# A change to a kernel

A Trainium2 kernel in raw Bass. Each change is traced through the code before it is run; then its result is given, and at the end why.

## The inputs

From the reference program:

~~~python
D_MODEL = 1024
BATCH = 1
SEQ = 1024
DEPTH = 1
GRID_W = 64
EPS = 1e-6
SSD_HEADS = 16
SSD_HEADDIM = 64
D_SSD = SSD_HEADS * SSD_HEADDIM
SSD_GROUPS = 4
SSD_HPG = SSD_HEADS // SSD_GROUPS
SSD_STATE = 128
SSD_CHUNK = 128
CONV_W = 5
D_XBC = D_SSD + 2 * SSD_GROUPS * SSD_STATE
NA_HEADS = 16
NA_HEADDIM = 64
D_NA = NA_HEADS * NA_HEADDIM
NA_KH = 8
NA_KW = 16
NA_QB = 16
NA_KB = NA_QB + NA_KW
PEER_HEADS = 8
PEER_NKEYS = 128
PEER_EXPERTS = PEER_NKEYS * PEER_NKEYS
PEER_TOPK = 16
PEER_DKEY = 256
PEER_DHALF = PEER_DKEY // 2
PEER_CHUNK = 128
IN_SIZES = (D_SSD, D_XBC, SSD_HEADS, SSD_HEADS, 3 * D_NA, D_MODEL, D_MODEL)
D_IN = sum(IN_SIZES)
IN_OFFSETS = [int(o) for o in np.cumsum(IN_SIZES)[:-1]]
kernel_name = "hybrid_ssd_natten_peer_block"
_drawn_inputs = setup_inputs
def setup_inputs(seed: int = 0) -> dict:
    key = jax.random.key(seed)
    ks = jax.random.split(key, 32)
    f32 = jnp.float32
    nrm = lambda k, shape, s: jax.random.normal(k, shape, f32) * s
    dt0 = jnp.exp(jax.random.uniform(ks[8], (DEPTH, 2, SSD_HEADS), f32) * (np.log(0.1) - np.log(0.001)) + np.log(0.001))
    dt_bias = dt0 + jnp.log(-jnp.expm1(-dt0))
    a_log = jnp.log(jax.random.uniform(ks[9], (DEPTH, 2, SSD_HEADS), f32, 1.0, 16.0))
    return {
        "x": nrm(ks[0], (BATCH, SEQ, D_MODEL), 1.0),
        "c": nrm(ks[1], (BATCH, D_MODEL), 1.0),
        "w_ada": nrm(ks[2], (DEPTH, D_MODEL, 6 * D_MODEL), D_MODEL ** -0.5),
        "b_ada": nrm(ks[3], (DEPTH, 6 * D_MODEL), 0.01),
        "norm1_g": 1.0 + nrm(ks[4], (DEPTH, D_MODEL), 0.05),
        "w_in": nrm(ks[5], (DEPTH, D_MODEL, D_IN), D_MODEL ** -0.5),
        "conv_w": nrm(ks[6], (DEPTH, CONV_W, D_XBC), CONV_W ** -0.5),
        "conv_b": nrm(ks[7], (DEPTH, D_XBC), 0.01),
        "dt_bias_f": dt_bias[:, 0],
        "dt_bias_b": dt_bias[:, 1],
        "a_log_f": a_log[:, 0],
        "a_log_b": a_log[:, 1],
        "d_skip": 1.0 + nrm(ks[10], (DEPTH, SSD_HEADS), 0.1),
        "ssd_norm_g": 1.0 + nrm(ks[11], (DEPTH, D_SSD), 0.05),
        "w_ssd_br": nrm(ks[12], (DEPTH, D_SSD, D_MODEL), D_SSD ** -0.5),
        "na_rpb": nrm(ks[13], (DEPTH, NA_HEADS, 2 * NA_KH - 1, 2 * NA_KW - 1), 0.1),
        "w_na_br": nrm(ks[14], (DEPTH, D_NA, D_MODEL), D_NA ** -0.5),
        "w_out": nrm(ks[15], (DEPTH, D_MODEL, D_MODEL), D_MODEL ** -0.5),
        "norm2_g": 1.0 + nrm(ks[16], (DEPTH, D_MODEL), 0.05),
        "peer_wq": nrm(ks[17], (DEPTH, D_MODEL, PEER_HEADS * PEER_DKEY), D_MODEL ** -0.5),
        "peer_keys": nrm(ks[18], (DEPTH, 2, PEER_NKEYS, PEER_DHALF), PEER_DHALF ** -0.5),
        "peer_u": nrm(ks[19], (DEPTH, PEER_EXPERTS, D_MODEL), D_MODEL ** -0.5),
        "peer_v": nrm(ks[20], (DEPTH, PEER_EXPERTS, D_MODEL), PEER_HEADS ** -0.5),
        "final_g": 1.0 + nrm(ks[21], (D_MODEL,), 0.05),
    }
def setup_inputs(seed=0):
    import zlib
    import numpy as np
    out = dict(_drawn_inputs(seed))
    spreads = {}
    factors = {'b_ada': 3.12, 'conv_b': 6.682, 'd_skip': 4.704, 'ssd_norm_g': 2.842, 'na_rpb': 4.343}
    for name, (base, spread) in spreads.items():
        noise = np.random.default_rng([zlib.crc32(name.encode()), seed]).standard_normal(out[name].shape)
        drawn = base * np.exp(spread * noise) if base else spread * noise
        out[name] = __import__('jax').numpy.asarray(drawn.astype(out[name].dtype))
    for name, factor in factors.items():
        out[name] = (out[name] * factor).astype(out[name].dtype)
    return out
~~~

## The kernel

This version passes the check below. Parts that the changes do not touch are left out, as marked.

~~~python
import numpy as np
import concourse.bass as bass
from concourse import mybir
from contextlib import ExitStack
P = 128
SEQ, DM = 1024, 1024
TT = SEQ // P
KD = DM // P
HALF = 512
GRID_W, GRID_H = 64, SEQ // 64
EPS = 1e-6
SSD_HEADS, HEADDIM, GROUPS, HPG, STATE = 16, 64, 4, 4, 128
CONV_W = 5
D_XBC = DM + 2 * GROUPS * STATE
XBC_BLOCKS = D_XBC // P
NA_HEADS, NA_KH, NA_KW = 16, 8, 16
PAIRS = NA_HEADS // 2
COL_Z, COL_XBC = 0, DM
COL_DT = COL_XBC + D_XBC
COL_QKV = COL_DT + 2 * SSD_HEADS
COL_GATES = COL_QKV + 3 * DM
MODS = 6 * DM
BIAS_ROWS, BIAS_COLS = 17, 128
BIAS_PAD = 48
PAD_ROWS = (BIAS_ROWS + 1) // 2
SLOTS = 16
MASKED = -1.0e30
PEER_HEADS, NKEYS, TOPK, DHALF = 8, 128, 16, 128
QW = PEER_HEADS * 2 * DHALF
PICKS = PEER_HEADS * TOPK
LOWEST = -3.0e38
def build_program(nc, a, out):
    f32, f32r = mybir.dt.float32, mybir.dt.float32r
    def scratch(name, shape):
        return nc.dram_tensor(name, shape, f32).ap()
    mod_scr = scratch("mod_scr", [MODS])
# ... lines 37 to 42 left out
    with top:
        def opener(ctx):
            def sb(name, shape, dt=f32):
                return ctx.enter_context(nc.sbuf_tensor(name, shape, dt))
            return sb
        def banks(ctx, name, n):
            return ctx.enter_context(nc.psum_tensor(name, [P, n * HALF], f32))
        stored = nc.alloc_semaphore(name="out_stored")
        held = []
        def sem(name):
            held.append(nc.alloc_semaphore(name=name))
            return held[-1]
        def retire_semaphores():
            nc.clear_and_free_semaphores(held)
            nc.all_engine_barrier()
            held.clear()
# ... lines 59 to 61 left out
        with mid:
# ... lines 63 to 68 left out
            X = sbm("X", [P, TT, DM])
            y_rstd = sbm("y_rstd", [P, TT])
            scan = ExitStack()
            with scan:
                sbs = opener(scan)
                BT = sbs("BT", [P, GROUPS, SEQ])
                CT = sbs("CT", [P, GROUPS, SEQ])
# ... lines 76 to 91 left out
def stage_condition(nc, a, opener, banks, sem, consts, xs, whole, n1, cT, mod_scr):
    ALU, ACT = mybir.AluOpType, mybir.ActivationFunctionType
    ident, upto, since, after, before, ones = consts
    ROWS = 3 * KD
    ctx = ExitStack()
    with ctx:
# ... lines 98 to 119 left out
        def ev_count(k, by_act):
            return sum((i % 3 == 1) == by_act for i in range(k + 1))
        with nc.Block() as block:
            @block.sync
            def _(sp):
                w_ada = a["w_ada"][0].rearrange("(k p) n -> p k n", p=P)
                x_v = a["x"][0].rearrange("(t p) d -> p t d", p=P)
                sp.dma_start(c_rows[:, :], a["c"].rearrange("a (k p) -> (a k) p", p=P)).then_inc(s_small, 16)
                sp.dma_start(rows[0:KD, :], a["norm1_g"][0].rearrange("(k p) -> k p", p=P)).then_inc(s_small, 16)
                sp.dma_start(rows[KD:, :], a["b_ada"][0, 0:2 * DM].rearrange("(r p) -> r p", p=P)).then_inc(s_small, 16)
                for i in range(2):
                    sp.dma_start(xs[:, 4 * i:4 * i + 4, :], x_v[:, 4 * i:4 * i + 4, :]).then_inc(s_x[i], 16)
                for k in range(KD):
                    sp.dma_start(ada[:, k, :], w_ada[:, k, 0:2 * DM]).then_inc(s_ada[k], 16)
            @block.gpsimd
            def _(pool):
                nc.gpsimd.memset(ident[:, :], 0.0).then_inc(const_zero, 1)
                for m in (upto, since, after, before):
                    nc.gpsimd.memset(m[:, :], 1.0).then_inc(const_zero, 1)
                nc.gpsimd.memset(ones[:, :], 1.0).then_inc(const_zero, 1)
                pool.wait_ge(const_zero, 6)
                nc.gpsimd.affine_select(out=ident[:, :], in_=ident[:, :], compare_op=ALU.not_equal, fill=1.0,
                                        base=0, pattern=[[-1, P]], channel_multiplier=1).then_inc(const_done, 1)
                for m, sign, op in ((upto, -1, ALU.is_ge), (since, 1, ALU.is_ge), (after, 1, ALU.is_gt), (before, -1, ALU.is_gt)):
                    nc.gpsimd.affine_select(out=m[:, :], in_=m[:, :], compare_op=op, fill=0.0, base=0,
                                            pattern=[[-sign, P]], channel_multiplier=sign).then_inc(const_done, 1)
# ... lines 146 to 206 left out
            def _(pe):
# ... lines 208 to 213 left out
                for k in range(KD):
# ... lines 215 to 219 left out
                    if k >= 3:
                        o = k - 3
                        pe.wait_ge(ev_act if o % 3 == 1 else ev_dve, ev_count(o, o % 3 == 1))
                    for t in range(TT):
                        last = nc.tensor.transpose(ps_n[k % 3][:, t * P:(t + 1) * P], xs[:, t, k * P:(k + 1) * P], ident[:, :])
                    last.then_inc(tr_done, 1)
def stage_project(nc, a, opener, banks, sem, w_in, ident, ones, n1, cT, X, BT, CT, dt, dA, mod_scr, rpb_scr):
    f32r = mybir.dt.float32r
    ALU, ACT = mybir.AluOpType, mybir.ActivationFunctionType
    NH2 = 2 * SSD_HEADS
    RW, RS = 2, 2
    DT_BLOCK = 0
    ctx = ExitStack()
    with ctx:
# ... lines 234 to 249 left out
        AC = 4 * DM // XBC_BLOCKS
        MB = 4 * DM // P
# ... lines 252 to 268 left out
        with nc.Block() as block:
            @block.sync
            def _(sp):
                def load_x(b):
                    sp.dma_start(w_x[:, b % RW, :, :], w_in[:, :, COL_XBC + b * P:COL_XBC + (b + 1) * P]).then_inc(s_wx[b % RW], 16)
                def load_ada(b):
                    c0 = 2 * DM + b * AC
                    sp.dma_start(ada[:, b % 2, :, :], w_ada[:, :, c0:c0 + AC]).then_inc(s_ada[b % 2], 16)
# ... lines 277 to 279 left out
                sp.dma_start(taps_rows[CONV_W * XBC_BLOCKS:, :], a["conv_b"][0].rearrange("(b p) -> b p", p=P)).then_inc(s_small, 16)
                sp.dma_start(dt_bias[:, 0:SSD_HEADS], a["dt_bias_f"][0].partition_broadcast(P)).then_inc(s_small, 16)
                sp.dma_start(dt_bias[:, SSD_HEADS:], a["dt_bias_b"][0].partition_broadcast(P)).then_inc(s_small, 16)
                sp.dma_start(a_exp[:, 0:SSD_HEADS], a["a_log_f"][0].partition_broadcast(P)).then_inc(s_small, 16)
                sp.dma_start(a_exp[:, SSD_HEADS:], a["a_log_b"][0].partition_broadcast(P)).then_inc(s_small, 16)
                sp.dma_start(w_dt[:, :, :], w_in[:, :, COL_DT:COL_DT + NH2]).then_inc(s_small, 16)
                load_ada(0)
# ... lines 287 to 294 left out
                sp.wait_ge(rows_done, 1)
                sp.dma_start(mod_scr[2 * DM:].rearrange("(r p) -> r p", p=P), mod_rows[:, :]).then_inc(s_modw, 16)
                sp.wait_ge(s_modw, 32)
            @block.gpsimd
# ... lines 299 to 322 left out
                def split_hi(b):
                    act.wait_ge(s_wx[b % RW], 16 * (b // RW + 1))
                    if b >= RS:
                        act.wait_ge(x_mm, b - RS + 1)
                    nc.scalar.activation(w_parts[0][:, b % RS, :, :], w_x[:, b % RW, :, :], ACT.Copy).then_inc(hi_done, 1)
# ... lines 328 to 367 left out
                def split_lo(b):
                    v.wait_ge(s_wx[b % RW], 16 * (b // RW + 1))
                    v.wait_ge(hi_done, b + 2)
                    if b >= RS:
                        v.wait_ge(x_mm, b - RS + 1)
                    nc.vector.tensor_tensor(w_parts[1][:, b % RS, :, :], w_x[:, b % RW, :, :], w_parts[0][:, b % RS, :, :],
                                            ALU.subtract).then_inc(lo_done, 1)
# ... lines 375 to 467 left out
def exact_products(nc, bank, stationary, moving, ks):
    for k in ks:
        for n, (left, right) in enumerate(((0, 0), (0, 1), (1, 0))):
            last = nc.tensor.matmul(bank, stationary(left, k), moving(right, k), start=(k == 0 and n == 0), stop=(k == KD - 1 and n == 2))
    return last
def stage_gates(nc, opener, banks, sem, w_in, n1, zg_scr):
    f32r = mybir.dt.float32r
    ALU, ACT = mybir.AluOpType, mybir.ActivationFunctionType
    cols = [COL_Z, COL_Z + HALF] + [COL_GATES + i * HALF for i in range(4)]
    CB, KH = len(cols), KD // 2
    RP, RS = KD + KH, 4
    ctx = ExitStack()
    with ctx:
        sb = opener(ctx)
        w = sb("w_z", [P, 2, KH, HALF])
        parts = [sb(f"w_z_{part}", [P, RP, HALF], f32r) for part in ("hi", "lo")]
# ... lines 484 to 488 left out
        def wait_used(engine, q):
            n, k = divmod(q, KD)
            if q >= 0:
                if k < KD - 1:
                    engine.wait_ge(used, n * (KD - 1) + k + 1)
                else:
                    engine.wait_ge(mm_done, (n + 1) * TT)
        with nc.Block() as block:
            @block.sync
            def _(sp):
                def load(u):
                    n, half = divmod(u, 2)
                    sp.dma_start(w[:, half, :, :], w_in[:, half * KH:(half + 1) * KH, cols[n]:cols[n] + HALF]).then_inc(s_w[half], 16)
# ... lines 502 to 515 left out
            def _(act):
                def split_hi(n, k):
                    q = n * KD + k
                    act.wait_ge(s_w[k // KH], 16 * (n + 1))
                    wait_used(act, q - RP)
                    nc.scalar.activation(parts[0][:, q % RP, :], w[:, k // KH, k % KH, :], ACT.Copy).then_inc(hi_done, 1)
                for k in range(KD):
                    split_hi(0, k)
                for m in range(CB * TT):
                    n, t = divmod(m, TT)
                    act.wait_ge(mm_done, m + 1)
                    if m >= RS:
                        act.wait_ge(s_st[m % RS], 16 * (m // RS))
                    nc.scalar.activation(staged[:, m % RS, :], ps[m % 4][:, :], ACT.Silu if n < 2 else ACT.Sigmoid).then_inc(act_done, 1)
                    if n + 1 < CB and t in (3, 4):
                        for k in range((t - 3) * KH // 2, (t - 2) * KH // 2):
# ... lines 532 to 536 left out
            def _(v):
                for q in range(CB * KD):
                    n, k = divmod(q, KD)
                    v.wait_ge(s_w[k // KH], 16 * (n + 1))
                    v.wait_ge(hi_done, q + 1)
                    wait_used(v, q - RP)
                    nc.vector.tensor_tensor(parts[1][:, q % RP, :], w[:, k // KH, k % KH, :], parts[0][:, q % RP, :],
                                            ALU.subtract).then_inc(lo_done, 1)
# ... lines 545 to 559 left out
def stage_attention(nc, a, opener, banks, sem, w_in, ident, n1, rpb_scr, na_scr):
    f32 = mybir.dt.float32
    ALU, ACT, AX = mybir.AluOpType, mybir.ActivationFunctionType, mybir.AxisListType
    UPP = 2 * TT
    UNITS = PAIRS * UPP
    f32r = mybir.dt.float32r
    SPAN = NA_KH * GRID_W + GRID_W
# ... lines 567 to 570 left out
    GROUP = (("v", 0), ("v", 1), ("t", 0), ("q", 0), ("t", 1), ("q", 1), ("k", 0), ("k", 1))
    items = [(g, i) for g, (kind, _) in enumerate(GROUP) for i in range(4 if kind == "t" else 8)]
    cost = [0.25 if GROUP[g][0] == "t" else 1.0 for g, _ in items]
    parts = [[] for _ in range(UPP)]
# ... lines 575 to 577 left out
    KINDS = "vqk"
    SPLIT_AFTER = (1, 5, 7)
# ... lines 580 to 582 left out
    with ctx:
# ... lines 584 to 589 left out
        V = sb("V", [P, 2, TT, P])
        bias = sb("bias", [P, 2, SLOTS, GRID_W])
        colmask = sb("colmask", [P, GRID_W])
        S = sb("S", [P, 2, SPAN])
        PT = sb("PT", [P, 2, 5, P])
# ... lines 595 to 597 left out
        O = sb("O", [P, 2, TT, HEADDIM])
# ... lines 599 to 611 left out
        def groups_before(p):
            return p * len(GROUP)
        def wait_for_split(engine, c):
            engine.wait_ge(s_w[c % 2], 16 * (c // 2 + 1))
            if c >= 2:
                engine.wait_ge(proj_mm, groups_before((c - 2) // 3) + SPLIT_AFTER[(c - 2) % 3] + 1)
        with nc.Block() as block:
            @block.sync
            def _(sp):
                def load_w(c):
                    p, kind = divmod(c, 3)
                    if p < PAIRS:
                        if c >= 2:
                            sp.wait_ge(lo_done, c - 1)
                        c0 = COL_QKV + "qkv".index(KINDS[kind]) * DM + p * P
                        sp.dma_start(w[:, c % 2, :, :], w_in[:, :, c0:c0 + P]).then_inc(s_w[c % 2], 16)
                def load_bias(h):
                    for r in range(2):
                        src = rpb_scr[h, 1 - r:1 - r + SLOTS, :, :].rearrange("s q k -> q s k")
                        sp.dma_start(bias[r * GRID_W:(r + 1) * GRID_W, h % 2, :, :], src).then_inc(s_bias[h % 2], 16)
# ... lines 632 to 671 left out
                def proj_evac(p, g):
                    kind, half = GROUP[g]
                    n = groups_before(p) + g
                    act.wait_ge(proj_mm, n + 1)
                    if kind == "t":
                        dst, src = V[:, p % 2, 4 * half:4 * half + 4, :], ps_j[n % 2][:, :].rearrange("p (t n) -> p t n", t=4)
                    else:
                        whole = dict(q=qT[:, p % 2, :], k=kT[:, p % 2, :], v=vT[:, :])[kind]
                        dst, src = whole[:, half * HALF:(half + 1) * HALF], ps_j[n % 2][:, :]
                    nc.scalar.activation(dst, src, ACT.Copy).then_inc(proj_ev, 1)
                def probs_evac(u):
                    j = u % TT
                    act.wait_ge(pt_mm, u + 1)
                    if u >= 2:
                        act.wait_ge(pv_done, u - 1)
                    nc.scalar.activation(PT[:, u % 2, 0:4, :], ps_p[:, 0:HALF].rearrange("p (b n) -> p b n", b=4), ACT.Copy).then_inc(pt_ev, 1)
                    if inner[j]:
                        nc.scalar.activation(PT[0:GRID_W, u % 2, 4, :], ps_p[0:GRID_W, HALF:HALF + P], ACT.Copy).then_inc(pt_ev2, 1)
                def split_hi(c):
                    if c < 3 * PAIRS:
                        wait_for_split(act, c)
                        nc.scalar.activation(w_parts[0][:, c % 2, :, :], w[:, c % 2, :, :], ACT.Copy).then_inc(hi_done, 1)
# ... lines 694 to 717 left out
                def scale_out(u):
                    p, s = divmod(u, UPP)
                    hh, j = divmod(s, TT)
                    v.wait_ge(exp_done, u + 1)
                    nc.vector.reciprocal(rinv[:, u % 2:u % 2 + 1], rsum[:, u % 2:u % 2 + 1]).then_inc(rinv_done, 1)
                    v.wait_ge(pv_done, u + 1)
                    v.wait_ge(rinv_done, u + 1)
                    if j == 0 and p >= 1:
                        v.wait_ge(s_out[hh], 16 * p)
                    nc.vector.tensor_scalar(O[:, hh, j, :], ps_o,
                                            rinv[:, u % 2:u % 2 + 1], None, ALU.mult).then_inc(o_done, 1)
                def split_lo(c):
                    if c < 3 * PAIRS:
                        wait_for_split(v, c)
                        v.wait_ge(hi_done, c + 1)
                        nc.vector.tensor_tensor(w_parts[1][:, c % 2, :, :], w[:, c % 2, :, :], w_parts[0][:, c % 2, :, :],
                                                ALU.subtract).then_inc(lo_done, 1)
# ... lines 735 to 763 left out
            def _(pe):
                def project(p, part):
                    for g, i in part:
                        kind, half = GROUP[g]
# ... lines 768 to 789 left out
                for u in range(UNITS + 1):
# ... lines 791 to 805 left out
                    if u >= 1:
# ... lines 807 to 809 left out
                        if t >= 1:
                            pe.wait_ge(pt_ev, t)
                            pe.wait_ge(pt_ev2, inner_before(t)) if inner_before(t) else None
                        if inner[j] and t >= 1:
                            pe.wait_ge(o_done, t)
# ... lines 815 to 839 left out
def stage_ssd(nc, a, opener, banks, sem, consts, X, BT, CT, dt, dA, zg_scr, y_rstd):
    f32 = mybir.dt.float32
    ALU, ACT, AX = mybir.AluOpType, mybir.ActivationFunctionType, mybir.AxisListType
    ident, upto, since, after, before, ones = consts
    H, GP = SSD_HEADS, HPG * HEADDIM
    UNITS = TT * GROUPS
    TAB = TT * H
    ctx = ExitStack()
    with ctx:
# ... lines 849 to 860 left out
        E = sb("E", [P, 2, HPG, P])
        cb = sb("cb", [P, 2, P])
        M = sb("M", [P, 2, 2, HPG, P])
        off = sb("off", [P, 2, GP])
        skip = sb("skip", [P, GP])
        Y = sb("Y", [P, DM])
# ... lines 867 to 883 left out
        def by_head(t, n=H, w=HEADDIM):
            return t.unsqueeze(2).broadcast_to([P, n, w])
        def heads(t):
            return t.rearrange("p (h e) -> p h e", e=HEADDIM)
        with nc.Block() as block:
            @block.sync
            def _(sp):
                sp.dma_start(d_skip[:, :], a["d_skip"][0].partition_broadcast(P)).then_inc(s_skip, 16)
                for c in range(TT):
                    if c >= 2:
                        sp.wait_ge(gated, c - 1)
                    sp.dma_start(z[:, c % 2, :], zg_scr[0, c * P:(c + 1) * P, :]).then_inc(s_z[c % 2], 16)
# ... lines 896 to 899 left out
                def build_rhs(u):
                    c, g = divmod(u, GROUPS)
                    if u >= 2:
                        pool.wait_ge(a_mm, u - 1)
                    for d, mask in ((0, upto), (1, since)):
                        nc.gpsimd.tensor_tensor(rhs[:, u % 2, d, :, :], mask[:, :].unsqueeze(1).broadcast_to([P, HPG, P]),
                                                dA[:, c, d * H + g * HPG:d * H + (g + 1) * HPG].unsqueeze(2).broadcast_to([P, HPG, P]),
                                                ALU.mult).then_inc(rhs_done, 1)
                def scale_x(c):
                    if c >= 2:
                        pool.wait_ge(y_mm, (c - 1) * GROUPS)
                    for d in range(2):
                        nc.gpsimd.tensor_tensor(heads(x_dt[:, c % 2, d, :]), heads(X[:, c, :]), by_head(dt[:, c, d * H:(d + 1) * H]),
                                                ALU.mult).then_inc(xdt_done, 1)
                def scale_for_state(c):
                    if c < TT - 1:
                        pool.wait_ge(w_done, 2)
                        if c >= 1:
                            pool.wait_ge(fst_mm, c)
                        nc.gpsimd.tensor_tensor(heads(xf_state[:, :]), heads(X[:, c, :]), by_head(w_state[:, 0, c, :]),
                                                ALU.mult).then_inc(xf_done, 1)
# ... lines 921 to 952 left out
                def scale_xb(n):
                    c = TT - 1 - n
                    if n >= 2:
                        v.wait_ge(bst_mm, n - 1)
                    nc.vector.tensor_tensor(heads(xb_state[:, n % 2, :]), heads(X[:, c, :]), by_head(w_state[:, 1, c, :]), ALU.mult).then_inc(xb_done, 1)
# ... lines 958 to 1034 left out
            def _(pe):
# ... lines 1036 to 1046 left out
                def states(c, x_src, done):
                    for g in range(GROUPS):
                        last = nc.tensor.matmul(ps_st[:, g * GP:(g + 1) * GP], Bt[:, c, g * STATE:(g + 1) * STATE],
                                                x_src[:, g * GP:(g + 1) * GP], start=True, stop=True)
                    last.then_inc(done, 1)
# ... lines 1052 to 1058 left out
                def decays(u):
                    pe.wait_ge(rhs_done, 2 * u + 2)
                    if u >= 2:
                        pe.wait_ge(e_done, u - 1)
                    nc.tensor.matmul(ps_a[u % 2][:, :], after[:, :], rhs[:, u % 2, 0, :, :].rearrange("p h l -> p (h l)"), start=True, stop=False)
                    nc.tensor.matmul(ps_a[u % 2][:, :], before[:, :], rhs[:, u % 2, 1, :, :].rearrange("p h l -> p (h l)"),
                                     start=False, stop=True).then_inc(a_mm, 1)
                def scores(u):
                    c, g = divmod(u, GROUPS)
                    if u:
                        pe.wait_ge(cb_read, 2 * u)
                    nc.tensor.matmul(ps_cb[:, 0:P], BT[:, g, c * P:(c + 1) * P], CT[:, g, c * P:(c + 1) * P],
                                     start=True, stop=True).then_inc(cb_mm, 1)
# ... lines 1072 to 1074 left out
                for u in range(UNITS):
# ... lines 1076 to 1079 left out
                    if g == 0:
                        pe.wait_ge(fwd_done, c) if c else pe.wait_ge(zero_done, 2)
                    if u:
                        pe.wait_ge(off_read, 2 * u)
# ... lines 1084 to 1102 left out
def stage_merge(nc, a, opener, banks, sem, ident, X, y_rstd, zg_scr, na_scr, mix_scr):
    f32r = mybir.dt.float32r
    ALU, ACT = mybir.AluOpType, mybir.ActivationFunctionType
    ctx = ExitStack()
    with ctx:
# ... lines 1108 to 1113 left out
        RI = 2
# ... lines 1115 to 1120 left out
        RW = len(w_slots)
# ... lines 1122 to 1128 left out
        with nc.Block() as block:
            @block.sync
            def _(sp):
                def load(t):
                    rows = slice(t * P, (t + 1) * P)
                    sp.dma_start(o_in[:, t % RI, :], na_scr[rows, :]).then_inc(s_in[t % RI], 16)
                    for i in range(2):
                        sp.dma_start(gates[:, t % RI, i, :], zg_scr[1 + i, rows, :]).then_inc(s_in[t % RI], 16)
                sp.dma_start(g_rows[:, :], a["ssd_norm_g"][0].rearrange("(k p) -> k p", p=P)).then_inc(s_g, 16)
                for n in range(2 * KD):
                    if n >= RW:
                        sp.wait_ge(w_lo_done, n - RW + 1)
                    rows = slice((n % KD) * P, (n % KD + 1) * P)
                    sp.dma_start(w_slots[n % RW], a["w_ssd_br" if n < KD else "w_na_br"][0, rows, :]).then_inc(s_w[n % RW], 16)
                    if n == 0:
                        load(0)
# ... lines 1145 to 1157 left out
                def weights_hi(i):
                    for k in range(KD):
                        n = i * KD + k
                        act.wait_ge(s_w[n % RW], 16 * (n // RW + 1))
                        nc.scalar.activation(w_hi[:, i, k, :], w_slots[n % RW], ACT.Copy).then_inc(w_hi_done, 1)
# ... lines 1163 to 1177 left out
                def weights_lo(i):
                    for k in range(KD):
                        n = i * KD + k
                        v.wait_ge(s_w[n % RW], 16 * (n // RW + 1))
                        v.wait_ge(w_hi_done, n + 1)
                        nc.vector.tensor_tensor(w_lo[:, i, k, :], w_slots[n % RW], w_hi[:, i, k, :], ALU.subtract).then_inc(w_lo_done, 1)
# ... lines 1184 to 1216 left out
            def _(pe):
                pe.wait_ge(s_g, 16)
                nc.tensor.transpose(ps_b[0][:, 0:KD], g_rows[:, :], ident[0:KD, 0:KD]).then_inc(g_mm, 1)
                def turn(t):
                    pe.wait_ge(s_in[t % RI], 48 * (t // RI + 1))
                    for i, src in ((0, X[:, t, :]), (1, o_in[:, t % RI, :])):
                        if t:
                            pe.wait_ge(t_lo, 2 * (t - 1) + i + 1)
                        for k in range(KD):
                            last = nc.tensor.transpose(ps_t[i][:, k * P:(k + 1) * P], src[:, k * P:(k + 1) * P], ident[:, :])
                        last.then_inc(t_mm, 1)
                turn(0)
                pe.wait_ge(g_ev, 1)
                for t in range(TT):
                    for i in range(2):
                        if 1 <= t < TT - 1 and i == 1:
                            turn(t + 1)
                        pe.wait_ge(t_lo, 2 * t + i + 1)
# ... lines 1235 to 1238 left out
                        for h in range(2):
                            cols = slice(h * HALF, (h + 1) * HALF)
                            last = exact_products(nc, ps_b[i][:, cols], lambda part, k: inT[part][:, i, k, :],
                                                  lambda part, k: w_hi[:, i, k, cols] if part == 0 else w_lo[:, i, k, cols], range(KD))
                        last.then_inc(b_mm, 1)
                    if t == 0:
                        turn(1)
def stage_peer(nc, a, opener, banks, sem, ident, mod_scr, mix_scr, out, s_out):
    f32, u32 = mybir.dt.float32, mybir.dt.uint32
    ALU, ACT, AX = mybir.AluOpType, mybir.ActivationFunctionType, mybir.AxisListType
    RU, RV, RD, RH, RI = 4, 4, 4, 3, 3
    ctx = ExitStack()
    with ctx:
# ... lines 1252 to 1255 left out
        keysT = sb("keysT", [P, 2, P])
        gate1 = sb("gate1", [P, DM])
        shift2 = sb("shift2", [P, DM])
        gain2 = sb("gain2", [P, DM])
        gate2 = sb("gate2", [P, DM])
        final_g = sb("final_g", [P, DM])
        h = sb("h", [P, RH, DM])
        n2 = sb("n2", [P, 2, DM])
# ... lines 1264 to 1285 left out
        e_f = sb("e_f", [P, 2, TOPK])
        top = sb("top", [P, PEER_HEADS, TOPK])
        gates = sb("gatesF", [P, 2, PEER_HEADS, TOPK])
        gsum = sb("gsum", [P, 1])
        idx = sb("idx", [P, RI, PICKS], u32)
        dots = sb("dots", [P, PICKS])
        weight = sb("weight", [P, PICKS])
        acc = banks(ctx, "acc", 2)
        ps_A = banks(ctx, "ps_A", 2)
        ps_B = banks(ctx, "ps_B", 2)
        ps_C = banks(ctx, "ps_C", 2)
        s_wo, s_wq = [sem("f_wo0"), sem("f_wo1")], [sem("f_wq0"), sem("f_wq1")]
        s_keys, s_rows, s_mix = sem("f_keys"), sem("f_rows"), sem("f_mix")
        s_h = [sem(f"f_h{i}") for i in range(RH)]
        s_u = [sem(f"f_u{i}") for i in range(RU)]
        s_v = [sem(f"f_v{i}") for i in range(RV)]
        iota_done, iota_ready, gain_done, keys_mm, keys_ev = (
            sem("f_iota"), sem("f_iota16"), sem("f_gain"), sem("f_keysmm"), sem("f_keysev"))
        step_mm, step_ev, h_done, mean_done, root_done, n2_done, topk_done = (
            sem("f_step"), sem("f_ev"), sem("f_hd"), sem("f_mean"), sem("f_root"), sem("f_n2"), sem("f_topk"))
        u_used, v_used, diag_done, act_done, weight_done, shifted, exp_done = (
            sem("f_uused"), sem("f_vused"), sem("f_diag"), sem("f_act"), sem("f_weight"), sem("f_shift"), sem("f_exp"))
        acc_read, fin_mean, fin_root, fin_done, chain = (
            sem("f_accread"), sem("f_fmean"), sem("f_froot"), sem("f_fin"), sem("f_chain"))
        STEPS = ("mixT", "project", "n2T", "query0", "qT0", "score0", "query1", "qT1", "score1")
        BANKS = dict(mixT=ps_A, project=ps_B, n2T=ps_A, query0=ps_C, qT0=ps_A, score0=ps_C, query1=ps_B, qT1=ps_A, score1=ps_B)
        EVACS = tuple(s for s in STEPS if s != "project")
        PE_SLOT = dict(mixT=1, project=4, n2T=25, query0=29, qT0=41, score0=44, query1=47, qT1=59, score1=62)
        PART_SLOTS, PARTS = 3, 4
        H_SLOT, ROOT_SLOT, N_SLOT, TOPK_SLOT = 15, 18, 20, 48
        EXP_AT, GELU_AT, WEIGHT_AT = 1, 1, 3
        LAG = 24
        ROUTE_PARTS = 4
        PHASES = range(-1, TT + 1)
        def slots(i):
            return range(PICKS if i < TT else LAG + 5)
        def lagging(i, j):
            n = i * PICKS + j - LAG
            return (n, n // PICKS, n % PICKS) if 0 <= n < TT * PICKS else (None, None, None)
        def route_parts(i, j):
            parts = []
            if i == -1 and j >= TOPK_SLOT and j < TOPK_SLOT + ROUTE_PARTS:
                parts.append((0, 0, j - TOPK_SLOT))
            if i == 0 and j < ROUTE_PARTS * (PEER_HEADS - 1):
                parts.append((0, 1 + j // ROUTE_PARTS, j % ROUTE_PARTS))
            if 0 <= i < TT - 1 and j >= TOPK_SLOT and (j - TOPK_SLOT) % 2 == 0:
                part = (j - TOPK_SLOT) // 2
                if part < PEER_HEADS * ROUTE_PARTS:
                    parts.append((i + 1, part // ROUTE_PARTS, part % ROUTE_PARTS))
            return parts
        def exps(i, j):
            n = i * PICKS + j - EXP_AT
            return [(t, hd) for t, hd, part in route_parts(n // PICKS, n % PICKS) if part == ROUTE_PARTS - 1]
        def head_after(i, j, slots_after):
            n = i * PICKS + j - slots_after + 1
            if n > 0 and n % TOPK == 0 and n <= TT * PICKS:
                return divmod(n // TOPK - 1, PEER_HEADS)
            return None
        def steps_done(t, name):
            return len(STEPS) * t + STEPS.index(name) + 1
        def heads_done(t, hd):
            return PEER_HEADS * t + hd + 1
        def evacs_done(t, name):
            return len(EVACS) * t + EVACS.index(name) + 1
        with nc.Block() as block:
            @block.sync
            def _(sp):
                def load_mixed(t):
                    sp.dma_start(mixed[:, :], mix_scr[t * P:(t + 1) * P, :]).then_inc(s_mix, 16)
                def load_x(t):
                    sp.dma_start(h[:, t % RH, :], a["x"][0, t * P:(t + 1) * P, :]).then_inc(s_h[t % RH], 16)
                load_mixed(0)
                load_x(0)
                for half in range(2):
                    cols = slice(half * HALF, (half + 1) * HALF)
                    sp.dma_start(w_out[:, :, cols], a["w_out"][0].rearrange("(k p) n -> p k n", p=P)[:, :, cols]).then_inc(s_wo[half], 16)
                for i, row in enumerate((gate1, shift2, gain2, gate2)):
                    sp.dma_start(row[:, :], mod_scr[(2 + i) * DM:(3 + i) * DM].partition_broadcast(P)).then_inc(s_rows, 16)
                sp.dma_start(tmp[:, :], a["norm2_g"][0].partition_broadcast(P)).then_inc(s_rows, 16)
                sp.dma_start(final_g[:, :], a["final_g"].partition_broadcast(P)).then_inc(s_rows, 16)
                sp.dma_start(keys[:, :, :], a["peer_keys"][0].rearrange("z n d -> n z d")).then_inc(s_keys, 16)
                for half in range(2):
                    cols = slice(half * DM, (half + 1) * DM)
                    sp.dma_start(w_q[:, :, cols], a["peer_wq"][0].rearrange("(k p) n -> p k n", p=P)[:, :, cols]).then_inc(s_wq[half], 16)
                for i in PHASES:
                    t = i + 2
                    if t < TT:
                        sp.wait_ge(step_mm, steps_done(t - 1, "mixT"))
                        load_mixed(t)
                    if i >= 1:
                        sp.wait_ge(fin_done, i)
                        sp.dma_start(out[0, (i - 1) * P:i * P, :], tmp[:, :]).then_inc(s_out, 16)
                    if t < TT:
                        load_x(t)
                sp.wait_ge(s_out, 16 * TT)
            @block.gpsimd
            def _(pool):
                nc.gpsimd.iota(iota_i[:, :], pattern=[[1, TOPK]], base=0, channel_multiplier=0).then_inc(iota_done, 1)
                def gather(table, ring, r, t, j, done):
                    pool.indirect_dma_start(ring[:, r, :], None, table,
                                            bass.IndirectOffsetOnAxis(ap=idx[:, t % RI, j:j + 1], axis=0)).then_inc(done, 16)
                for i in range(TT + 1):
                    for j in slots(i):
# ... lines 1389 to 1393 left out
                        if i < TT:
                            if j % TOPK == 0:
                                pool.wait_ge(topk_done, heads_done(i, j // TOPK))
                            n = i * PICKS + j
                            if n >= RU:
# ... lines 1399 to 1401 left out
            def _(act):
                act.wait_ge(keys_mm, 1)
                nc.scalar.activation(keysT[:, :, :], ps_C[:, 0:2 * P].rearrange("p (z n) -> p z n", z=2), ACT.Copy).then_inc(keys_ev, 1)
                def evacuate(t, name):
                    act.wait_ge(step_mm, steps_done(t, name))
                    src = BANKS[name]
                    if name in ("mixT", "n2T"):
                        dst = inT[:, :, :].rearrange("p k n -> p (k n)")
                    elif name in ("qT0", "qT1"):
                        dst = qT[:, :, :].rearrange("p k n -> p (k n)")
                    else:
                        half = int(name[-1])
                        dst = qs[:, half * DM:(half + 1) * DM]
                        if name == "query0" and t:
                            act.wait_ge(topk_done, PEER_HEADS * t)
                    nc.scalar.activation(dst, src[:, :], ACT.Copy).then_inc(step_ev, 1)
                events = {PE_SLOT[s] + (PART_SLOTS * (PARTS - 1) + 2 if s in ("query0", "query1") else 2): s for s in EVACS}
                for i in PHASES:
                    t = i + 1
                    for j in slots(i):
                        for tr, hd in exps(i, j):
                            act.wait_ge(shifted, heads_done(tr, hd))
                            g = gates[:, tr % 2, hd, :]
                            nc.scalar.activation(g, g, ACT.Exp).then_inc(exp_done, 1)
                        after = head_after(i, j, GELU_AT)
                        if after:
                            tu, hd = after
# ... lines 1429 to 1432 left out
                        if n is not None:
                            if jv % TOPK == 0:
                                act.wait_ge(weight_done, heads_done(tv, jv // TOPK))
                            if n >= RD:
                                act.wait_ge(v_used, n - RD + 1)
                            nc.scalar.activation(diag[:, n % RD, :], ident[:, :], ACT.Copy, scale=weight[:, jv:jv + 1]).then_inc(diag_done, 1)
                        if j == LAG + 2 and i >= 1:
                            act.wait_ge(fin_mean, i)
                            nc.scalar.activation(stat[:, 1:2], stat[:, 1:2], ACT.Sqrt).then_inc(fin_root, 1)
                        if t < TT:
                            if j in events:
                                evacuate(t, events[j])
                            if j == ROOT_SLOT:
                                act.wait_ge(mean_done, t + 1)
                                nc.scalar.activation(stat[:, 0:1], stat[:, 0:1], ACT.Sqrt).then_inc(root_done, 1)
            @block.vector
            def _(v):
                links = [0]
                def link(ins):
                    links[0] += 1
                    ins.then_inc(chain, 1)
                    v.wait_ge(chain, links[0])
                v.wait_ge(iota_done, 1)
                link(nc.vector.tensor_copy(iota16[:, :], iota_i[:, :]))
                v.wait_ge(s_rows, 96)
                link(nc.vector.scalar_tensor_tensor(out=gain2[:, :], in0=gain2[:, :], scalar=1.0, in1=tmp[:, :], op0=ALU.add, op1=ALU.mult))
                def residual(t):
                    ht = h[:, t % RH, :]
                    v.wait_ge(step_mm, steps_done(t, "project"))
                    link(nc.vector.tensor_tensor(n2[:, t % 2, :], ps_B[:, :], gate1[:, :], ALU.mult))
                    v.wait_ge(s_h[t % RH], 16 * (t // RH + 1))
                    nc.vector.tensor_tensor(ht, ht, n2[:, t % 2, :], ALU.add).then_inc(h_done, 1)
                    v.wait_ge(h_done, t + 1)
                    link(nc.vector.tensor_tensor_reduce(out=junk[:, :], in0=ht, in1=ht, scale=1.0, scalar=0.0, op0=ALU.mult, op1=ALU.add,
                                                        accum_out=stat[:, 0:1]))
                    nc.vector.tensor_scalar(stat[:, 0:1], stat[:, 0:1], 1.0 / DM, EPS, ALU.mult, ALU.add).then_inc(mean_done, 1)
                def second_norm(t):
                    v.wait_ge(root_done, t + 1)
                    link(nc.vector.reciprocal(stat[:, 0:1], stat[:, 0:1]))
                    link(nc.vector.scalar_tensor_tensor(out=n2[:, t % 2, :], in0=h[:, t % RH, :], scalar=stat[:, 0:1], in1=gain2[:, :],
                                                        op0=ALU.mult, op1=ALU.mult))
                    nc.vector.tensor_tensor(n2[:, t % 2, :], n2[:, t % 2, :], shift2[:, :], ALU.add).then_inc(n2_done, 1)
                    v.wait_ge(n2_done, t + 1)
                def top16(values, spare, val, ind):
                    link(nc.vector.max(val[:, 0:8], values))
                    link(nc.vector.max_index(ind[:, 0:8], val[:, 0:8], values))
                    link(nc.vector.match_replace(spare, val[:, 0:8], values, LOWEST))
                    link(nc.vector.max(val[:, 8:16], spare))
                    link(nc.vector.max_index(ind[:, 8:16], val[:, 8:16], spare))
                def route(t, hd, part):
                    if part < 2:
                        if hd % (PEER_HEADS // 2) == 0 and part == 0:
                            v.wait_ge(step_ev, evacs_done(t, "score0" if hd == 0 else "score1"))
                        b = 2 * hd + part
                        top16(qs[:, b * P:(b + 1) * P], rest[:, :], best[:, part, :], where[:, part, :])
                    elif part == 2:
                        best_pairs(hd)
                    else:
                        experts(t, hd)
                def best_pairs(hd):
                    link(nc.vector.tensor_copy(where_f[:, :, :], where[:, :, :]))
                    link(nc.vector.tensor_tensor(cand[:, :, :], best[:, 0, :].unsqueeze(2).broadcast_to([P, TOPK, TOPK]),
                                                 best[:, 1, :].unsqueeze(1).broadcast_to([P, TOPK, TOPK]), ALU.add))
                    top16(cand[:, :, :].rearrange("p a b -> p (a b)"), cand2[:, :], top[:, hd, :], pos[:, :])
                def experts(t, hd):
# ... lines 1498 to 1508 left out
                    ins = nc.vector.scalar_tensor_tensor(out=idx[:, t % RI, hd * TOPK:(hd + 1) * TOPK], in0=e_f[:, 0, :],
                                                         scalar=float(NKEYS), in1=e_f[:, 1, :], op0=ALU.mult, op1=ALU.add)
                    ins.then_inc(topk_done, 1)
                    v.wait_ge(topk_done, heads_done(t, hd))
                    if t >= 2:
                        v.wait_ge(weight_done, heads_done(t - 2, hd))
                    nc.vector.tensor_tensor(gates[:, t % 2, hd, :], top[:, hd, :], top[:, hd, 0:1].broadcast_to([P, TOPK]),
                                            ALU.subtract).then_inc(shifted, 1)
                def weigh(t, hd):
                    g = gates[:, t % 2, hd, :]
                    picks = slice(hd * TOPK, (hd + 1) * TOPK)
                    v.wait_ge(exp_done, heads_done(t, hd))
                    link(nc.vector.tensor_reduce(gsum[:, :], g, AX.X, ALU.add))
                    link(nc.vector.reciprocal(gsum[:, :], gsum[:, :]))
                    v.wait_ge(act_done, heads_done(t, hd))
                    if t:
                        v.wait_ge(diag_done, (t - 1) * PICKS + (hd + 1) * TOPK)
                    nc.vector.scalar_tensor_tensor(out=weight[:, picks], in0=dots[:, picks], scalar=gsum[:, 0:1], in1=g,
                                                   op0=ALU.mult, op1=ALU.mult).then_inc(weight_done, 1)
                    v.wait_ge(weight_done, heads_done(t, hd))
                def finish_sum(t):
                    ht = h[:, t % RH, :]
                    v.wait_ge(v_used, (t + 1) * PICKS)
                    if t:
                        v.wait_ge(s_out, 16 * t)
                    nc.vector.tensor_tensor(tmp[:, :], acc[:, :], gate2[:, :], ALU.mult).then_inc(acc_read, 1)
                    v.wait_ge(acc_read, t + 1)
                    link(nc.vector.tensor_tensor(ht, ht, tmp[:, :], ALU.add))
                    link(nc.vector.tensor_tensor_reduce(out=junk[:, :], in0=ht, in1=ht, scale=1.0, scalar=0.0, op0=ALU.mult, op1=ALU.add,
                                                        accum_out=stat[:, 1:2]))
                    nc.vector.tensor_scalar(stat[:, 1:2], stat[:, 1:2], 1.0 / DM, EPS, ALU.mult, ALU.add).then_inc(fin_mean, 1)
                def finish_norm(t):
                    v.wait_ge(fin_root, t + 1)
                    link(nc.vector.reciprocal(stat[:, 1:2], stat[:, 1:2]))
                    nc.vector.scalar_tensor_tensor(out=tmp[:, :], in0=h[:, t % RH, :], scalar=stat[:, 1:2], in1=final_g[:, :],
                                                   op0=ALU.mult, op1=ALU.mult).then_inc(fin_done, 1)
                    v.wait_ge(fin_done, t + 1)
                for i in PHASES:
                    t = i + 1
                    for j in slots(i):
                        after = head_after(i, j, WEIGHT_AT)
                        if after:
                            weigh(*after)
                        if i >= 1 and j == LAG:
                            finish_sum(i - 1)
                        if i >= 1 and j == LAG + 4:
                            finish_norm(i - 1)
                        if 0 <= i < TT:
# ... lines 1557 to 1562 left out
                        if t < TT:
                            if j in (H_SLOT, N_SLOT) and 0 <= i:
                                v.wait_ge(u_used, i * PICKS + j + 1)
                            if j == H_SLOT:
                                residual(t)
                            if j == N_SLOT:
                                second_norm(t)
                        for part in route_parts(i, j):
                            route(*part)
            @block.tensor
            def _(pe):
# ... lines 1574 to 1578 left out
                def transposes(bank, src, t, name):
                    for k in range(KD):
                        last = nc.tensor.transpose(bank[:, k * P:(k + 1) * P], src[:, k * P:(k + 1) * P], ident[:, :])
                    last.then_inc(step_mm, 1)
                def columns(bank, part, w, c0):
                    half, ks = part // 2, part % 2
                    c0 += half * HALF
                    for k in range(ks * KD // 2, (ks + 1) * KD // 2):
                        last = nc.tensor.matmul(bank[:, half * HALF:(half + 1) * HALF], inT[:, k, :], w[:, k, c0:c0 + HALF],
                                                start=(k == 0), stop=(k == KD - 1))
                    if part == PARTS - 1:
                        last.then_inc(step_mm, 1)
                def run(t, name, part):
                    bank = BANKS[name]
                    if name == "mixT":
                        pe.wait_ge(s_mix, 16 * (t + 1))
                        if t:
                            pe.wait_ge(step_ev, evacs_done(t - 1, "score1"))
                        transposes(bank, mixed[:, :], t, name)
                    elif name == "project":
                        if part == 0:
                            pe.wait_ge(step_ev, evacs_done(t, "mixT"))
                        if part in (0, 2):
                            pe.wait_ge(s_wo[part // 2], 16)
# ... lines 1603 to 1606 left out
                    elif name in ("query0", "query1"):
                        if part == 0:
                            pe.wait_ge(step_ev, evacs_done(t, "n2T"))
                            pe.wait_ge(h_done, t + 1)
                            pe.wait_ge(s_wq[int(name[-1])], 16)
# ... lines 1612 to 1616 left out
                    else:
                        half = int(name[-1])
                        pe.wait_ge(step_ev, evacs_done(t, "qT0" if half == 0 else "qT1"))
                        for b in range(KD):
                            last = nc.tensor.matmul(bank[:, b * P:(b + 1) * P], qT[:, b, :], keysT[:, b % 2, :], start=True, stop=True)
# ... lines 1622 to 1643 left out
_INS = ["x", "c", "w_ada", "b_ada", "norm1_g", "w_in", "conv_w", "conv_b", "dt_bias_f", "dt_bias_b", "a_log_f", "a_log_b",
        "d_skip", "ssd_norm_g", "w_ssd_br", "na_rpb", "w_na_br", "w_out", "norm2_g", "peer_wq", "peer_keys", "peer_u",
        "peer_v", "final_g"]
def kernel(**inputs):
# ... lines 1648 to 1651 left out
    for name in _INS:
        arr = np.ascontiguousarray(inputs[name])
        arrays[f"in_{name}"] = arr
        args[name] = nc.dram_tensor(f"in_{name}", arr.shape, mybir.dt.from_np(arr.dtype), kind="ExternalInput").ap()
    out = nc.dram_tensor("out", (1, SEQ, DM), mybir.dt.float32, kind="ExternalOutput").ap()
# ... lines 1657 to 1660 left out
~~~

## The check

Each version is built for the chip and then run in the instruction-level simulator with its race detector on. The run must end, and the outputs must be finite and agree with the reference within bounds. A version can fail by a data race, a semaphore race, a deadlock, NaN or inf, wrong values, a read of memory that it has not written, or a refusal by the build. The simulator fills memory that was never written with NaN and refuses most reads of bytes that still belong to an earlier tile.

## Change 1, to the kernel above

~~~diff
--- before.py
+++ after.py
@@ -1295,6 +1295,7 @@
         ps_B = banks(ctx, "ps_B", 2)
         ps_C = banks(ctx, "ps_C", 2)
         s_wo, s_wq = [sem("f_wo0"), sem("f_wo1")], [sem("f_wq0"), sem("f_wq1")]
+        s_end_rows = sem("f_endrows")
         s_keys, s_rows, s_mix = sem("f_keys"), sem("f_rows"), sem("f_mix")
         s_h = [sem(f"f_h{i}") for i in range(RH)]
         s_u = [sem(f"f_u{i}") for i in range(RU)]
@@ -1310,11 +1311,11 @@
         STEPS = ("mixT", "project", "n2T", "query0", "qT0", "score0", "query1", "qT1", "score1")
         BANKS = dict(mixT=ps_A, project=ps_B, n2T=ps_A, query0=ps_C, qT0=ps_A, score0=ps_C, query1=ps_B, qT1=ps_A, score1=ps_B)
         EVACS = tuple(s for s in STEPS if s != "project")
-        PE_SLOT = dict(mixT=1, project=4, n2T=25, query0=29, qT0=41, score0=44, query1=47, qT1=59, score1=62)
+        PE_SLOT = dict(mixT=1, project=4, n2T=25, query0=29, qT0=41, score0=44, query1=66, qT1=78, score1=81)
         PART_SLOTS, PARTS = 3, 4
-        H_SLOT, ROOT_SLOT, N_SLOT, TOPK_SLOT = 15, 18, 20, 48
+        H_SLOT, ROOT_SLOT, N_SLOT, TOPK_SLOT = 15, 18, 21, 56
         EXP_AT, GELU_AT, WEIGHT_AT = 1, 1, 3
-        LAG = 24
+        LAG = 20
         ROUTE_PARTS = 4
         PHASES = range(-1, TT + 1)
         def slots(i):
@@ -1323,11 +1324,14 @@
             n = i * PICKS + j - LAG
             return (n, n // PICKS, n % PICKS) if 0 <= n < TT * PICKS else (None, None, None)
         def route_parts(i, j):
+            half = ROUTE_PARTS * (PEER_HEADS // 2)
             parts = []
             if i == -1 and j >= TOPK_SLOT and j < TOPK_SLOT + ROUTE_PARTS:
                 parts.append((0, 0, j - TOPK_SLOT))
-            if i == 0 and j < ROUTE_PARTS * (PEER_HEADS - 1):
-                parts.append((0, 1 + j // ROUTE_PARTS, j % ROUTE_PARTS))
+            if i == 0:
+                for part in range(ROUTE_PARTS, 2 * half):
+                    if j == (3 * (part - ROUTE_PARTS) if part < half else 3 * (half - ROUTE_PARTS) + 2 * (part - half)):
+                        parts.append((0, part // ROUTE_PARTS, part % ROUTE_PARTS))
             if 0 <= i < TT - 1 and j >= TOPK_SLOT and (j - TOPK_SLOT) % 2 == 0:
                 part = (j - TOPK_SLOT) // 2
                 if part < PEER_HEADS * ROUTE_PARTS:
@@ -1359,14 +1363,15 @@
                 for half in range(2):
                     cols = slice(half * HALF, (half + 1) * HALF)
                     sp.dma_start(w_out[:, :, cols], a["w_out"][0].rearrange("(k p) n -> p k n", p=P)[:, :, cols]).then_inc(s_wo[half], 16)
-                for i, row in enumerate((gate1, shift2, gain2, gate2)):
+                for i, row in enumerate((gate1, shift2, gain2)):
                     sp.dma_start(row[:, :], mod_scr[(2 + i) * DM:(3 + i) * DM].partition_broadcast(P)).then_inc(s_rows, 16)
                 sp.dma_start(tmp[:, :], a["norm2_g"][0].partition_broadcast(P)).then_inc(s_rows, 16)
-                sp.dma_start(final_g[:, :], a["final_g"].partition_broadcast(P)).then_inc(s_rows, 16)
                 sp.dma_start(keys[:, :, :], a["peer_keys"][0].rearrange("z n d -> n z d")).then_inc(s_keys, 16)
                 for half in range(2):
                     cols = slice(half * DM, (half + 1) * DM)
                     sp.dma_start(w_q[:, :, cols], a["peer_wq"][0].rearrange("(k p) n -> p k n", p=P)[:, :, cols]).then_inc(s_wq[half], 16)
+                sp.dma_start(gate2[:, :], mod_scr[5 * DM:6 * DM].partition_broadcast(P)).then_inc(s_end_rows, 16)
+                sp.dma_start(final_g[:, :], a["final_g"].partition_broadcast(P)).then_inc(s_end_rows, 16)
                 for i in PHASES:
                     t = i + 2
                     if t < TT:
@@ -1412,8 +1417,8 @@
                     else:
                         half = int(name[-1])
                         dst = qs[:, half * DM:(half + 1) * DM]
-                        if name == "query0" and t:
-                            act.wait_ge(topk_done, PEER_HEADS * t)
+                        if t:
+                            act.wait_ge(topk_done, heads_done(t - 1, (half + 1) * PEER_HEADS // 2 - 1))
                     nc.scalar.activation(dst, src[:, :], ACT.Copy).then_inc(step_ev, 1)
                 events = {PE_SLOT[s] + (PART_SLOTS * (PARTS - 1) + 2 if s in ("query0", "query1") else 2): s for s in EVACS}
                 for i in PHASES:
@@ -1454,7 +1459,7 @@
                     v.wait_ge(chain, links[0])
                 v.wait_ge(iota_done, 1)
                 link(nc.vector.tensor_copy(iota16[:, :], iota_i[:, :]))
-                v.wait_ge(s_rows, 96)
+                v.wait_ge(s_rows, 64)
                 link(nc.vector.scalar_tensor_tensor(out=gain2[:, :], in0=gain2[:, :], scalar=1.0, in1=tmp[:, :], op0=ALU.add, op1=ALU.mult))
                 def residual(t):
                     ht = h[:, t % RH, :]
@@ -1529,6 +1534,7 @@
                 def finish_sum(t):
                     ht = h[:, t % RH, :]
                     v.wait_ge(v_used, (t + 1) * PICKS)
+                    v.wait_ge(s_end_rows, 32)
                     if t:
                         v.wait_ge(s_out, 16 * t)
                     nc.vector.tensor_tensor(tmp[:, :], acc[:, :], gate2[:, :], ALU.mult).then_inc(acc_read, 1)
~~~

### Trace

1. The hunks, in order.
 - A semaphore `s_end_rows` is allocated.
 - `PE_SLOT` moves query1 to 66, qT1 to 78 and score1 to 81. `N_SLOT` goes 20 to 21, `TOPK_SLOT` 48 to 56, `LAG` 24 to 20.
 - `route_parts` changes the slots of tile 0's parts in phase 0. It touches `best`, `where`, `where_f`, `cand`, `pos`, `top`, `idx`, `gates`, `topk_done` and `shifted`.
 - The SP queue drops `gate2` and `final_g` from `s_rows` and loads them after `w_q` on `s_end_rows`.
 - `evacuate` now waits on `topk_done` per half of `qs`.
 - The DVE wait on `s_rows` falls from 96 to 64.
 - `finish_sum` gains `v.wait_ge(s_end_rows, 32)`.

2. `s_end_rows`. Two DMAs add 16 each, and the only printed wait is for 32, their full sum. The Trainium skill's DMA page says that only the full count means all data has landed, and 32 is that count here. The first printed reader of `gate2` is the multiply in `finish_sum`, after the wait; `final_g` is read in `finish_norm`, later on the same engine. One more semaphore brings the stage from 42 to 43 names, a small growth. No tile is added.

3. `s_rows`. The loop over `(gate1, shift2, gain2)` gives 48 and the `norm2_g` load into `tmp` gives 16, so 64 in all, matching `v.wait_ge(s_rows, 64)`. The `mod_scr` offsets are 2, 3 and 4 times `DM`; `gate2` used i = 3, which is `5 * DM:6 * DM`, the same slice as now. These loads are sound.

4. Evacuation slots on ACT. `events` becomes: mixT 3, n2T 27, query0 29+9+2 = 40, qT0 43, score0 46, query1 66+9+2 = 77, qT1 80, score1 83. The keys are distinct and keep the order of `STEPS`. All are under 128, so each falls inside phases -1 to 6 for tiles 0 to 7.

5. Is `qs` overwritten too early? For tile t, query0 waits for `heads_done(t - 1, 3)` and query1 for `heads_done(t - 1, 7)`. For t = 1 these are 4 and 8. Head 3 of tile 0 ends at part 15, slot 3*(15-4) = 33, ahead of slot 40. Head 7 ends at part 31, slot 36 + 2*15 = 66, ahead of slot 77. If `topk_done` counts heads in order, the halves are protected. That ordering assumption is tested in step 8.

6. `LAG` 20. The first diag of a tile is at j = 20 and waits for head 0's weight. `head_after(i, j, 3)` gives head 0 when j - 2 = 16, so at j = 18, earlier. The last lagging pick of tile i-1 is at slot 19, and `finish_sum` at slot 20 waits for `v_used` of the whole tile. ACT takes the root at 22 and `finish_norm` is at 24, the last slot of phase TT with `LAG + 5` = 25 slots. `second_norm` at 21 uses `stat[:, 0:1]`, the finish uses `stat[:, 1:2]`. ROOT at 18 precedes N at 21, and n2T starts at 25. No cycle shows here.

7. Slots of the routing. Phase -1: slots 56 to 59 give (0,0,0) to (0,0,3), after score0's evacuation at 46. Phase 0, tile 0, with half = 16: parts 4 to 15 sit at slots 0, 3, ..., 33; parts 16 to 31 at 36, 38, ..., 66. Middle phase, say i = 3: only tile 4 is routed, at 56 + 2*part, from 56 to 118; head 4 begins at 88, after score1's evacuation at 83. Last routing phase i = 6 has the same form.
 Does phase 0 have two tiles in it at once? The second condition, `0 <= i < TT - 1 and j >= TOPK_SLOT`, also holds for i = 0. It adds tile 1's parts from slot 56, while tile 0 runs to 66. The two sequences overlap at 56, 58, 60, 62, 64 and 66. Before the change tile 0 ended at slot 27 and tile 1 began at 48.

8. The overlap by hand, tile 0's part first in each list:
 - 56: (0,6,2), (1,0,0)
 - 58: (0,6,3), (1,0,1)
 - 60: (0,7,0), (1,0,2)
 - 62: (0,7,1), (1,0,3)
 - 64: (0,7,2), (1,1,0)
 - 66: (0,7,3), (1,1,1)
 Values first: at 60, `route(0, 7, 0)` runs `top16` into `best[:, 0, :]` and `where[:, 0, :]`, which held tile 1 head 0's first half from slot 56. `best_pairs(0)` for tile 1 then adds head 7's keys to its own second half. Those scores are wrong.
 Counts next. `ins.then_inc(topk_done, 1)` in `experts` is the increment, issued once per head by DVE. Tile 0's last parts come at phase -1 slot 59, and phase 0 slots 9, 21, 33, 42, 50, 58. After slot 58 `topk_done` stands at 7, for heads 0 to 6.
 At slot 62 `route(1, 0, 3)` calls `experts(1, 0)`. Its increment makes `topk_done` 8. The next line is `v.wait_ge(topk_done, heads_done(t, hd))` with `heads_done(1, 0)` = 8*1 + 0 + 1 = 9.

9. Can anything else raise `topk_done` to 9? The missing increment is that of (0,7,3), at slot 66 on the same DVE stream, behind this wait. The other printed uses, in the ACT `evacuate` and the pool gather, are waits. Part of `experts` is left out, but the printed tail holds the single `ins.then_inc(topk_done, 1)`, and the earlier heads' identical waits pass with exactly one increment each: head 6 waits for 7 at slot 58. DVE therefore stops at phase 0, slot 62.

10. The effect elsewhere. `shifted` stays at 7, so ACT stops at `exps` for (1, 0), slot 63, which wants 9. Pool stops before tile 1, whose first gather wants 9. `fin_done` is never raised, and SP waits at `sp.wait_ge(fin_done, i)`. Nothing breaks the stall.

11. Does an earlier fault come first? Before slot 62 the overwritten `best` is written and read by DVE only, through `link`, each with a chain wait, so it is ordered. Its wrong scores reach no output before the stall. Tile 1's query0 evacuation at 40 waits for 4, met by slot 33. ps_B, used by query1, is guarded by `pe.wait_ge(h_done, t + 1)`. `run` is partly left out and is not judged.

12. Weighing. The load split and the per-half `qs` wait hold up. The new phase 0 spacing overlaps tile 1's routing, giving a clobbered `best` and a DVE wait for 9 on a count of 8. The wait is certain on every schedule, because DVE itself is the only printed producer, and the wrong values would only show if the run ended. The forecast is a hang.

Verdict before the run: it deadlocks (chance of passing: 2 in 100).

### Result

The version deadlocked.

~~~text
DeadlockException: Deadlock detected!
simulate(): machine quiescent with 24 timeline(s) still parked — deadlock:
  core 0 I-13585: parked on SemWait { wait: SyncWait { sync_type: semaphore, id: 125, ant_name: Some("f_step"), wait_mode: sem_ge_imm, wait_value: Some(19), wait_reg: None }, receive_overhead_ns: 0 }
  core 0 I-14074: parked on SemWait { wait: SyncWait { sync_type: semaphore, id: 133, ant_name: Some("f_vused"), wait_mode: sem_ge_imm, wait_value: Some(44), wait_reg: None }, receive_overhead_ns: 8 }
  core 0 I-22009: parked on SemWait { wait: SyncWait { sync_type: semaphore, id: 137, ant_name: Some("f_shift"), wait_mode: sem_ge_imm, wait_value: Some(9), wait_reg: None }, receive_overhead_ns: 8 }
  core 0 I-25139: parked on SemWait { wait: SyncWait { sync_type: semaphore, id: 131, ant_name: Some("f_topk"), wait_mode: sem_ge_imm, wait_value: Some(9), wait_reg: None }, receive_overhead_ns: 7 }
[cut]
~~~

## Trying a fix

Step 8 found it: `f_topk` 9 is DVE's `heads_done(1, 0)`, issued before tile 0's eighth increment. `f_shift` 9 is ACT's `exps` wait for the same head, `f_step` 19 is SP's `steps_done(2, "mixT")`, and `f_vused` 44 is likely Pool's ring wait. The remaining message is cut.

~~~diff
--- before.py
+++ after.py
@@ -1331,5 +1331,5 @@
             if i == 0:
                 for part in range(ROUTE_PARTS, 2 * half):
-                    if j == (3 * (part - ROUTE_PARTS) if part < half else 3 * (half - ROUTE_PARTS) + 2 * (part - half)):
+                    if j == (3 * (part - ROUTE_PARTS) if part < half else 3 * (half - ROUTE_PARTS) + part - half):
                         parts.append((0, part // ROUTE_PARTS, part % ROUTE_PARTS))
             if 0 <= i < TT - 1 and j >= TOPK_SLOT and (j - TOPK_SLOT) % 2 == 0:
~~~

Parts 16 to 31 of tile 0 now take slots 36 to 51, so its eighth increment precedes tile 1's first part at 56 and `best` is no longer shared by two open heads. Head 3 still ends at 33, before query0's evacuation at 40, and head 7 at 51, before 77. No count or space changes. The remaining risk is a second fault in left-out lines touched by `LAG` 20 or the later query1. Chance of passing: 92 in 100.

The patched version passed the check.

The run confirms that closing up parts 16 to 31 removes the stall; the patched version was not run on a chip. It cures the fault and adds no wait. It gives up the two-slot spacing of tile 0's heads 4 to 7, while heads 1 to 3 and the rest of the change stay. Pool's ring wait in the try was a guess at left-out lines. The check ran the hunks only together, so none is proven alone.

## Why change 1 failed

The code decides this case: a wait on a cumulative count cannot pass when the increments it still lacks come only later in the waiting engine's own stream. `v.wait_ge(topk_done, heads_done(t, hd))` assumes that heads are finished in order. Before the change tile 0 ended at slot 27 and tile 1 began at 48, which kept that order. A chip would hang as well (not run): the Trainium skill's page on debugging hangs lists an unsatisfiable wait as a usual cause.

The trace in hindsight. The forecast was right, by the right cause. Steps 7 to 9 decided it; their slots, the count of 8 and the wait for 9 all recount correctly.

Step 10 is false in "SP waits at `sp.wait_ge(fin_done, i)`". In phase 1, t = 3, and SP first meets `sp.wait_ge(step_mm, steps_done(t - 1, "mixT"))`, value 9*2 + 0 + 1 = 19, which the message shows unmet.

The result settles the doubt in step 9 over the left-out part of `experts`: nothing raised `topk_done` to 9. In the patched version tile 0 ends at slot 51, so the overwritten `best` of step 8 is gone too; no run showed its wrong values. That version keeps the split loads and the per-half `qs` wait, which supports steps 2, 3 and 5 in the simulator.

To carry over. When a change respaces one tile's work in a slot schedule, compute its last slot and compare it with the first slot of the next tile in the same phase; if a cumulative semaphore assumes head order, check that every earlier head increments before the waiting head.
